# RG-LRU gate matmuls repacked into 64-row halves and moved from the PJ banks to NM and MS

A Trainium2 kernel in raw Bass, reviewed for correctness before it was run.

## The reference

~~~python
import math
import jax, jax.numpy as jnp
from jax import lax
import numpy as np
D_MODEL = 1024
BATCH = 1
SEQ = 512
DEPTH = 1
DEC_BATCH = 1
DEC_SEQ = 32
PAST_LEN = 512
CHUNK = 64
D_LRU = 1024
LRU_BLOCKS = 16
LRU_BW = D_LRU // LRU_BLOCKS
LRU_C = 8.0
CONV_W = 4
M_HEADS = 4
M_HD = 256
D_M = M_HEADS * M_HD
CONV_CH = D_LRU + 2 * D_M
IN_COLS = CONV_CH + 2 * D_M + 2 * M_HEADS + 2 * D_MODEL
N_GROUPS = 4
EXP_PER_GROUP = 4
N_EXPERTS = N_GROUPS * EXP_PER_GROUP
TOP_K_IN_GROUP = 2
D_EXPERT = 512
EPS = 1e-6
kernel_name = "hawk_mlstm_hmoe_streaming_step"
def _rmsnorm(x, g):
    x32 = x.astype(jnp.float32)
    y = x32 * lax.rsqrt(jnp.mean(x32 * x32, axis=-1, keepdims=True) + EPS)
    return (y * g.astype(jnp.float32)).astype(x.dtype)
def _causal_conv(u, prev, w, b):
    L = u.shape[1]
    full = jnp.concatenate([prev.astype(u.dtype), u], axis=1)
    out = full[:, 0:L] * w[0]
    for tap in range(1, CONV_W):
        out = out + full[:, tap:tap + L] * w[tap]
    return out + b, full[:, -(CONV_W - 1):]
def _rg_lru(x, h0, w_r, b_r, w_i, b_i, lam):
    Bn, L, _ = x.shape
    f32 = jnp.float32
    xb = x.reshape(Bn, L, LRU_BLOCKS, LRU_BW)
    r = jax.nn.sigmoid(jnp.einsum('blnc,ncd->blnd', xb, w_r).reshape(Bn, L, D_LRU) + b_r)
    i = jax.nn.sigmoid(jnp.einsum('blnc,ncd->blnd', xb, w_i).reshape(Bn, L, D_LRU) + b_i)
    log_a = -LRU_C * r.astype(f32) * jax.nn.softplus(-lam.astype(f32))
    a = jnp.exp(log_a)
    u = jnp.sqrt(-jnp.expm1(2.0 * log_a)) * (i * x).astype(f32)
    def comb(c1, c2):
        a1, b1 = c1
        a2, b2 = c2
        return a1 * a2, a2 * b1 + b2
    a_cum, b_cum = lax.associative_scan(comb, (a, u), axis=1)
    h = b_cum + a_cum * h0.astype(f32)[:, None]
    return h.astype(x.dtype), h[:, -1]
def _block_len(L):
    if L <= CHUNK:
        return L
    return CHUNK if L % CHUNK == 0 else math.gcd(L, CHUNK)
def _mlstm(q, k, v, i_pre, f_pre, C0, n0, m0):
    Bn, L, H, Dh = q.shape
    T = _block_len(L)
    NC = L // T
    f32 = jnp.float32
    def vec_chunks(a):
        return a.astype(f32).reshape(Bn, NC, T, H, Dh).transpose(1, 0, 3, 2, 4)
    def gate_chunks(a):
        return a.astype(f32).reshape(Bn, NC, T, H).transpose(1, 0, 3, 2)
    qc = vec_chunks(q)
    kc = vec_chunks(k) * (Dh ** -0.5)
    vc = vec_chunks(v)
    ic = gate_chunks(i_pre)
    lfc = gate_chunks(jax.nn.log_sigmoid(f_pre.astype(f32)))
    tri = jnp.tril(jnp.ones((T, T), dtype=bool))
    def step(carry, inp):
        C, n, m = carry
        qb, kb, vb, ib, lf = inp
        b = jnp.cumsum(lf, axis=-1)
        dlog = b[..., :, None] - b[..., None, :] + ib[..., None, :]
        dlog = jnp.where(tri, dlog, -jnp.inf)
        m_inter = b + m[..., None]
        m_t = jnp.maximum(m_inter, jnp.max(dlog, axis=-1))
        s = jnp.einsum('bhtd,bhsd->bhts', qb, kb) * jnp.exp(dlog - m_t[..., None])
        inter = jnp.exp(m_inter - m_t)
        num = jnp.einsum('bhts,bhsd->bhtd', s, vb) + inter[..., None] * jnp.einsum('bhvk,bhtk->bhtv', C, qb)
        den = jnp.sum(s, axis=-1) + inter * jnp.einsum('bhk,bhtk->bht', n, qb)
        h = num / jnp.maximum(jnp.abs(den), jnp.exp(-m_t))[..., None]
        bT = b[..., -1]
        m_new = m_t[..., -1]
        wk = jnp.exp(bT[..., None] - b + ib - m_new[..., None])
        decay = jnp.exp(bT + m - m_new)
        C_new = decay[..., None, None] * C + jnp.einsum('bhtv,bhtk->bhvk', vb * wk[..., None], kb)
        n_new = decay[..., None] * n + jnp.einsum('bht,bhtk->bhk', wk, kb)
        return (C_new, n_new, m_new), h
    (C, n, m), hs = lax.scan(step, (C0.astype(f32), n0.astype(f32), m0.astype(f32)),
                             (qc, kc, vc, ic, lfc))
    h = hs.transpose(1, 0, 3, 2, 4).reshape(Bn, L, H, Dh)
    return h, C, n, m
def _hmoe(x, w_group, b_group, w_erouter, b_erouter, w_gate, w_up, w_down):
    Bn, L, D = x.shape
    t = x.reshape(-1, D)
    f32 = jnp.float32
    gl = (t @ w_group + b_group).astype(f32)
    gp = jax.nn.softmax(gl, axis=-1)
    _, g_idx = lax.top_k(gl, 1)
    p_g = jnp.take_along_axis(gp, g_idx, axis=-1)
    el = (jnp.einsum('nd,gde->nge', t, w_erouter) + b_erouter).astype(f32)
    el_sel = jnp.take_along_axis(el, g_idx[:, :, None], axis=1)[:, 0]
    top_v, top_i = lax.top_k(el_sel, TOP_K_IN_GROUP)
    w2 = jax.nn.softmax(top_v, axis=-1) * p_g
    expert_id = g_idx * EXP_PER_GROUP + top_i
    combine = jnp.sum(jax.nn.one_hot(expert_id, N_EXPERTS, dtype=f32) * w2[..., None], axis=1)
    combine = combine.astype(x.dtype)
    out = jnp.zeros_like(t)
    for e in range(N_EXPERTS):
        hid = jax.nn.silu(t @ w_gate[e]) * (t @ w_up[e])
        out = out + combine[:, e:e + 1] * (hid @ w_down[e])
    return out.reshape(Bn, L, D)
def _layer(x, conv_prev, h0, C0, n0, m0, p):
    (g_mix, w_in, b_igate, b_fgate, conv_w, conv_b, lru_wr, lru_br, lru_wi, lru_bi, lru_lambda,
     m_gn, w_pa, w_pb, w_out, g_ffn, w_group, b_group, w_erouter, b_erouter,
     w_gate, w_up, w_down) = p
    Bn, L, _ = x.shape
    xn = _rmsnorm(x, g_mix)
    z = xn @ w_in
    c0 = CONV_CH
    v = z[..., c0:c0 + D_M]
    o = z[..., c0 + D_M:c0 + 2 * D_M]
    off = c0 + 2 * D_M
    i_pre = z[..., off:off + M_HEADS] + b_igate
    f_pre = z[..., off + M_HEADS:off + 2 * M_HEADS] + b_fgate
    off2 = off + 2 * M_HEADS
    g_a = z[..., off2:off2 + D_MODEL]
    g_b = z[..., off2 + D_MODEL:]
    conv_out, conv_state = _causal_conv(z[..., :c0], conv_prev, conv_w, conv_b)
    lru_y, h_last = _rg_lru(conv_out[..., :D_LRU], h0, lru_wr, lru_br, lru_wi, lru_bi, lru_lambda)
    qk = jax.nn.silu(conv_out[..., D_LRU:])
    q = qk[..., :D_M].reshape(Bn, L, M_HEADS, M_HD)
    k = qk[..., D_M:].reshape(Bn, L, M_HEADS, M_HD)
    hm, C, n, m = _mlstm(q, k, v.reshape(Bn, L, M_HEADS, M_HD), i_pre, f_pre, C0, n0, m0)
    hm = hm * lax.rsqrt(jnp.mean(hm * hm, axis=-1, keepdims=True) + EPS)
    m_y = (hm.reshape(Bn, L, D_M) * m_gn.astype(jnp.float32)).astype(x.dtype) * jax.nn.sigmoid(o)
    merged = jax.nn.sigmoid(g_a) * (lru_y @ w_pa) + jax.nn.sigmoid(g_b) * (m_y @ w_pb)
    x = x + merged @ w_out
    x = x + _hmoe(_rmsnorm(x, g_ffn), w_group, b_group, w_erouter, b_erouter, w_gate, w_up, w_down)
    dt = x.dtype
    return x, (conv_state.astype(dt), h_last.astype(dt), C.astype(dt), n.astype(dt), m.astype(dt))
def _trunk(x, conv0, h00, C00, n00, m00, params, g_final):
    convs, hs, Cs, ns, ms = [], [], [], [], []
    for l in range(DEPTH):
        p = [a[l] for a in params]
        x, (cs, hl, C, n, m) = _layer(x, conv0[l], h00[l], C00[l], n00[l], m00[l], p)
        convs.append(cs); hs.append(hl); Cs.append(C); ns.append(n); ms.append(m)
    y = _rmsnorm(x, g_final)
    return y, jnp.stack(convs), jnp.stack(hs), jnp.stack(Cs), jnp.stack(ns), jnp.stack(ms)
def setup_inputs(seed: int = 0) -> dict:
    key = jax.random.key(seed)
    ks = jax.random.split(key, 40)
    f32 = jnp.float32
    def nrm(k, shape, scale):
        return jax.random.normal(k, shape, f32) * scale
    u = jax.random.uniform(ks[15], (DEPTH, D_LRU), f32, 0.9, 0.999)
    s = u ** (1.0 / LRU_C)
    lru_lambda = jnp.log(s) - jnp.log1p(-s)
    return {
        "x_prompt": nrm(ks[0], (BATCH, SEQ, D_MODEL), 1.0),
        "x_sample": nrm(ks[1], (DEC_BATCH, DEC_SEQ, D_MODEL), 1.0),
        "state_conv": nrm(ks[2], (DEPTH, DEC_BATCH, CONV_W - 1, CONV_CH), 1.0),
        "state_lru": nrm(ks[3], (DEPTH, DEC_BATCH, D_LRU), 0.5),
        "state_mlstm_C": nrm(ks[4], (DEPTH, DEC_BATCH, M_HEADS, M_HD, M_HD), 0.05),
        "state_mlstm_n": jnp.abs(nrm(ks[5], (DEPTH, DEC_BATCH, M_HEADS, M_HD), 0.1)),
        "state_mlstm_m": nrm(ks[6], (DEPTH, DEC_BATCH, M_HEADS), 0.5),
        "g_mix": 1.0 + nrm(ks[7], (DEPTH, D_MODEL), 0.02),
        "w_in": nrm(ks[8], (DEPTH, D_MODEL, IN_COLS), D_MODEL ** -0.5),
        "b_igate": nrm(ks[9], (DEPTH, M_HEADS), 0.1),
        "b_fgate": jnp.linspace(3.0, 6.0, M_HEADS, dtype=f32)[None] + nrm(ks[10], (DEPTH, M_HEADS), 0.1),
        "conv_w": nrm(ks[11], (DEPTH, CONV_W, CONV_CH), CONV_W ** -0.5),
        "conv_b": nrm(ks[12], (DEPTH, CONV_CH), 0.01),
        "lru_wr": nrm(ks[13], (DEPTH, LRU_BLOCKS, LRU_BW, LRU_BW), LRU_BW ** -0.5),
        "lru_br": nrm(ks[14], (DEPTH, D_LRU), 0.01),
        "lru_wi": nrm(ks[16], (DEPTH, LRU_BLOCKS, LRU_BW, LRU_BW), LRU_BW ** -0.5),
        "lru_bi": nrm(ks[17], (DEPTH, D_LRU), 0.01),
        "lru_lambda": lru_lambda,
        "m_gn": 1.0 + nrm(ks[18], (DEPTH, D_M), 0.02),
        "w_pa": nrm(ks[19], (DEPTH, D_LRU, D_MODEL), D_LRU ** -0.5),
        "w_pb": nrm(ks[20], (DEPTH, D_M, D_MODEL), D_M ** -0.5),
        "w_out": nrm(ks[21], (DEPTH, D_MODEL, D_MODEL), D_MODEL ** -0.5),
        "g_ffn": 1.0 + nrm(ks[22], (DEPTH, D_MODEL), 0.02),
        "w_group": nrm(ks[23], (DEPTH, D_MODEL, N_GROUPS), D_MODEL ** -0.5),
        "b_group": nrm(ks[24], (DEPTH, N_GROUPS), 0.01),
        "w_erouter": nrm(ks[25], (DEPTH, N_GROUPS, D_MODEL, EXP_PER_GROUP), D_MODEL ** -0.5),
        "b_erouter": nrm(ks[26], (DEPTH, N_GROUPS, EXP_PER_GROUP), 0.01),
        "w_gate": nrm(ks[27], (DEPTH, N_EXPERTS, D_MODEL, D_EXPERT), D_MODEL ** -0.5),
        "w_up": nrm(ks[28], (DEPTH, N_EXPERTS, D_MODEL, D_EXPERT), D_MODEL ** -0.5),
        "w_down": nrm(ks[29], (DEPTH, N_EXPERTS, D_EXPERT, D_MODEL), D_EXPERT ** -0.5),
        "g_final": 1.0 + nrm(ks[30], (D_MODEL,), 0.02),
    }
def reference(x_prompt, x_sample, state_conv, state_lru, state_mlstm_C, state_mlstm_n, state_mlstm_m,
              g_mix, w_in, b_igate, b_fgate, conv_w, conv_b, lru_wr, lru_br, lru_wi, lru_bi, lru_lambda,
              m_gn, w_pa, w_pb, w_out, g_ffn, w_group, b_group, w_erouter, b_erouter,
              w_gate, w_up, w_down, g_final):
    params = (g_mix, w_in, b_igate, b_fgate, conv_w, conv_b, lru_wr, lru_br, lru_wi, lru_bi, lru_lambda,
              m_gn, w_pa, w_pb, w_out, g_ffn, w_group, b_group, w_erouter, b_erouter,
              w_gate, w_up, w_down)
    dt = x_prompt.dtype
    Bp = x_prompt.shape[0]
    zc = jnp.zeros((DEPTH, Bp, CONV_W - 1, CONV_CH), dt)
    zh = jnp.zeros((DEPTH, Bp, D_LRU), dt)
    zC = jnp.zeros((DEPTH, Bp, M_HEADS, M_HD, M_HD), dt)
    zn = jnp.zeros((DEPTH, Bp, M_HEADS, M_HD), dt)
    zm = jnp.zeros((DEPTH, Bp, M_HEADS), dt)
    y_prompt, p_conv, p_lru, p_C, p_n, p_m = _trunk(x_prompt, zc, zh, zC, zn, zm, params, g_final)
    y_sample, s_conv, s_lru, s_C, s_n, s_m = _trunk(x_sample, state_conv, state_lru, state_mlstm_C,
                                                    state_mlstm_n, state_mlstm_m, params, g_final)
    return (y_prompt, y_sample, p_conv, p_lru, p_C, p_n, p_m, s_conv, s_lru, s_C, s_n, s_m)
_drawn_inputs = setup_inputs
def setup_inputs(seed=0):
    import zlib
    import numpy as np
    out = dict(_drawn_inputs(seed))
    spreads = {}
    factors = {'lru_br': 21.959,
     'lru_bi': 8.0,
     'm_gn': 15.573,
     'b_group': 21.807,
     'b_erouter': 37.21,
     'g_final': 7.529,
     'g_ffn': 4.177}
    for name, (base, spread) in spreads.items():
        noise = np.random.default_rng([zlib.crc32(name.encode()), seed]).standard_normal(out[name].shape)
        drawn = base * np.exp(spread * noise) if base else spread * noise
        out[name] = __import__('jax').numpy.asarray(drawn.astype(out[name].dtype))
    for name, factor in factors.items():
        out[name] = (out[name] * factor).astype(out[name].dtype)
    return out
~~~

## The kernel before

This version passed the check below.

Parts that the change does not touch are left out, as marked.

~~~python
from contextlib import ExitStack, contextmanager
import concourse.bass as bass
from concourse import mybir
P = 128
F32 = mybir.dt.float32
F32R = mybir.dt.float32r
BF16 = mybir.dt.bfloat16
I32 = mybir.dt.int32
U32 = mybir.dt.uint32
ALU = mybir.AluOpType
ACT = mybir.ActivationFunctionType
AX = mybir.AxisListType
ds = bass.ds
class Steps:
    def __init__(self, eng, sem):
        self.eng, self.sem, self.base, self.n = eng, sem, 0, 0
    def do(self, ins):
        self.n += 1
        ins.then_inc(self.sem, 1)
    def wait(self):
        self.eng.wait_ge(self.sem, self.base + self.n)
    def link(self, ins):
# ... lines 23 to 37 left out
):
    D = x_prompt.shape[2]
    LP, LS = x_prompt.shape[1], x_sample.shape[1]
    N = LP + LS
    HB = N // 2
    KT = D // P
    JP = LP // P
    J = JP + 1
    H, HD = state_mlstm_C.shape[2], state_mlstm_C.shape[3]
    CT = HD // P
    CONV = conv_w.shape[2]
    NCT = CONV // P
    TAPS = conv_w.shape[1]
    PAD = TAPS - 1
    LN_ = LP + PAD + LS + 1
    S0 = LP + PAD
    CIN = LN_ + PAD
    NG, EG = w_erouter.shape[1], w_erouter.shape[3]
    NE, F = w_gate.shape[1], w_gate.shape[3]
    FT = F // P
    NR = NG + NG * EG
    EXTRA = (2 * N) // P
    TILES = NE + EXTRA
    TAB = TILES + 2
    EPS = 1e-6
    LRU_C = 8.0
# ... lines 64 to 66 left out
    wpb = w_pb[0].rearrange("(k p) n -> p k n", p=P)
    wout = w_out[0].rearrange("(k p) n -> p k n", p=P)
    C_Q, C_K = D, D + H * HD
    C_V = CONV
    C_O = CONV + H * HD
    C_I = CONV + 2 * H * HD
    C_F = C_I + H
    C_A = C_F + H
    C_B = C_A + D
    GROUPS = [C_Q, C_Q + P, C_K, C_K + P, 0, P, C_V, C_V + P, C_O, C_O + P]
    NGR = len(GROUPS)
    RS = NGR // 2
    PJ_A0, PJ_B0, PJ_LOOP, PJ_HEAD = 2, 6, 16, 14
    PART_B = (4, 5, 6, 7, 10, 11)
    MS_HEAD, MS_PRE = 16, 14
    MS_COLS = 12
    MC = KT // 2
    with ExitStack() as ctx:
        def sem(name):
            return ctx.enter_context(nc.semaphore(name))
        def dram(name, shape, dt):
            return nc.dram_tensor(name, shape, dt, kind="Internal").ap()
        t_dram = dram("t_rows", [N, D], F32)
        y_dram = dram("expert_rows", [TILES * P, D], F32)
        rows_dram = dram("gate_rows", [2 * H * N + H * LS], F32)
        size = [0]
# ... lines 93 to 109 left out
        rounded = ctx.enter_context(nc.sbuf_tensor("MEM_R", [P, size[0]], F32R))
# ... lines 111 to 152 left out
        cout = at("cout", 2, CT, HD)
        nout = at("nout", 2, HD)
        og = at("og", CT, N)
        rs = at("rs", 2, N)
        ksum = at("nout", 2, HD)
        qs = at("qs", CT, LS)
        n0rep = at("n0rep", CT, P)
        n0row = at("n0row", HD)[0:1]
        out_rows = at("sel", 3, P)
        ident, ones, tri = at("ident", P), at("ones", P), at("tri", P)
        sel = at("sel", H, P)
        v1, v2, v1t, v2t = at("v1", P), at("v2", P), at("v1t", P), at("v2t", P)
        bd = at("bd", CT, 2, P)
        gcol = at("cols", J, 2 * H)
        cstate = at("cstate", 2, PAD, NCT)
        lst = at("lst", 2, KT)
        x_in = at("lru", J, D)
        gm_row = at("q", D)[0:1]
        bsig = xc
        row = {n: at("tmp", N, plus=m * N)[0:H] for m, n in enumerate(["i", "lf", "b"])}
        f_rows, f_abs = (at("tmp", N, plus=m * N)[32:32 + H] for m in range(2))
        row |= {n: at("og", N, plus=m * N)[0:H] for m, n in enumerate(["g", "M"])}
        row |= {n: at("v", N, plus=m * N)[0:H] for m, n in enumerate(["mt", "t1"])}
        row |= {n: at("rs", N, plus=m * N)[0:H] for m, n in enumerate(["wk", "ex"])}
        inter_row = at("nout", LS)[0:H]
# ... lines 178 to 213 left out
        CH = MC * F
# ... lines 215 to 225 left out
        T = late(0, J, D)
# ... lines 227 to 251 left out
        NX = TAB - NE
# ... lines 253 to 260 left out
        AA = bf_words[:, bf0:bf0 + (J + 1) * NE].rearrange("p (j n) -> p j n", j=J + 1)
# ... lines 262 to 279 left out
        fin = T
        PJ = ctx.enter_context(nc.psum_tensor("PJ", [P, 4, 512], F32))
        MS = ctx.enter_context(nc.psum_tensor("MS", [P, 2, 512], F32))
        NM = ctx.enter_context(nc.psum_tensor("NM", [P, 2, 512], F32))
        vec_in, small_in, consts = sem("vec_in"), sem("small_in"), sem("consts")
        x_in_landed = [sem(f"x_in_landed{j}") for j in range(J)]
        raw_in = [sem(f"raw_in{n}") for n in range(RS)]
        hi_done, lo_done = sem("hi_done"), sem("lo_done")
        c0_in, bd_in, head_out = sem("c0_in"), sem("bd_in"), sem("head_out")
        small_out, rows_zeroed, waits_passed = sem("small_out"), sem("rows_zeroed"), sem("waits_passed")
        ms_full, ms_free, pj_full, pj_free = sem("ms_full"), sem("ms_free"), sem("pj_full"), sem("pj_free")
        nm_full, nm_free = sem("nm_full"), sem("nm_free")
        steps_v, steps_a, steps_p = sem("steps_v"), sem("steps_a"), sem("steps_p")
        x_root, xn_ready, xh_ready, x_split = sem("x_root"), sem("xn_ready"), sem("xh_ready"), sem("x_split")
        gmix_in, gmix_spread, v_turned = sem("gmix_in"), sem("gmix_spread"), sem("v_turned")
        lam_log, f_log, cl_ready = sem("lam_log"), sem("f_log"), sem("cl_ready")
        rows_scanned, rows_ready = sem("rows_scanned"), sem("rows_ready")
        rows_out, rows_back, gcol_ready = sem("rows_out"), sem("rows_back"), sem("gcol_ready")
        dist_ready, dexp_ready, masked = sem("dist_ready"), sem("dexp_ready"), sem("masked")
        conv_done, sig_ready, silu_done = sem("conv_done"), sem("sig_ready"), sem("silu_done")
        decay_ready, poly_ready, root_ready, lru_done = sem("decay_ready"), sem("poly_ready"), sem("root_ready"), sem("lru_done")
        sq_ready, rms_root, my_done = sem("sq_ready"), sem("rms_root"), sem("my_done")
        dsum_ready, ksum_ready, sq_summed = sem("dsum_ready"), sem("ksum_ready"), sem("sq_summed")
        branch_hi, last_states, rows_copied = sem("branch_hi"), sem("last_states"), sem("rows_copied")
        branch_split = [sem(f"branch_split{m}") for m in range(2)]
# ... lines 305 to 315 left out
            [sem(f"chunk_{what}{c}") for c in range(6)] for what in ("in", "hi", "lo", "used"))
        xg_in, xT_full, xT_hi, xgT_ready = sem("xg_in"), sem("xT_full"), sem("xT_hi"), sem("xgT_ready")
        sg_ready, gs_ready, hid_ready, hT_full, hT_hi, hidT_ready = (
            sem(n) for n in ("sg_ready", "gs_ready", "hid_ready", "hT_full", "hT_hi", "hidT_ready"))
        y_ready, y_out, moe_done = sem("y_ready"), sem("y_out"), sem("moe_done")
        last_full, last_copied = sem("last_full"), sem("last_copied")
        ya_in = [sem(f"ya_in{j}") for j in range(J)]
        sum_ready, sum_squares, fin_root, fin_out = (
            sem(n) for n in ("sum_ready", "sum_squares", "fin_root", "fin_out"))
        fin_ready = [sem(f"fin_ready{j}") for j in range(J)]
        rows_of = [P] * JP + [LS]
        CONSTS, LATE_CONSTS = [0], [0]
        NCONST, NLATE = 12, 13
        ORDER = [JP] + list(range(JP))
        HALF = D // 2
        V_HEAD = 62
        FIN_SETS = (range(0, 3), range(3, J))
        NCT2 = D // P
        NPJ, NMS = PJ_LOOP + (H - 1) * PJ_HEAD, MS_PRE + H * MS_HEAD
        W_MIX = 1 + H * NGR
        W_OUT = W_MIX + 4 * NCT2
        THREE = ((0, 0), (1, 0), (0, 1))
        def tok(j):
            return slice(P * j, P * j + rows_of[j])
        def part_a(hd):
            return PJ_A0 if isinstance(hd, int) and hd == 0 else hd * PJ_HEAD + (PJ_LOOP - PJ_HEAD)
        def part_b(hd):
            return hd * PJ_HEAD + PJ_B0
        def use_of(hd, g):
# ... lines 345 to 357 left out
        out_low = NM[LS:2 * LS, 1, :]
        def await_step(eng, semaphore, value):
            eng.wait_ge(semaphore, value)
            eng.sem_inc(waits_passed, 1)
# ... lines 362 to 367 left out
        def _(sp):
            def group(cols, w_slot):
                sp.dma_start(raw[w_slot], win[:, :, cols]).then_inc(raw_in[w_slot], 16)
            for j in range(J):
                src = x_prompt[0, tok(j), :] if j < JP else x_sample[0]
# ... lines 373 to 386 left out
            for cols, c0_ in ((slice(0, 32), C_I), (slice(32, P), C_F)):
                sp.dma_start(raw[RS - 1][:, :, cols], win[:, :, c0_:c0_ + cols.stop - cols.start]).then_inc(raw_in[RS - 1], 16)
            for dst, src in ((b_i, b_igate[0]), (b_f, b_fgate[0]), (m0, state_mlstm_m[0, 0])):
                sp.dma_start(dst, src.rearrange("(h a) -> h a", a=1)).then_inc(small_in, 16)
            def load_group(hd, g, wait=True):
                if wait:
                    await_step(sp, pj_full, group_used(hd, g - RS) if g >= RS else group_used(hd - 1, g - RS + NGR))
                group(ds(GROUPS[g] + hd * CT * P, P), g % RS)
            def load_gates(hd):
                for m, w in enumerate((lru_wr, lru_wi)):
                    for half in range(2):
                        blocks = w[0].rearrange("(h c f) p d -> h f p c d", c=CT, f=2)
                        side = slice(64 * half, 64 * half + 64)
                        sp.dma_start(bd[side, :, m, side], blocks[ds(hd, 1), half].rearrange("a p c d -> p (a c) d"))\
                            .then_inc(bd_in, 16)
            def load_state(hd):
                sp.dma_start(c0, state_mlstm_C[0, 0, ds(hd, 1)].rearrange("a (c p) k -> p (a c) k", p=P)).then_inc(c0_in, 16)
                sp.dma_start(n0row, state_mlstm_n[0, 0, ds(hd, 1)]).then_inc(c0_in, 16)
            def store_state(hd, evicted=14):
                await_step(sp, ms_free, hd * MS_HEAD + (MS_PRE + 2 + evicted))
                for m, (dC, dn) in enumerate(((p_C, p_n), (s_C, s_n))):
                    sp.dma_start(dC[0, 0, ds(hd, 1)].rearrange("a (c p) k -> p (a c) k", p=P), cout[:, m]).then_inc(head_out, 16)
                    sp.dma_start(dn[0, 0, ds(hd, 1)], nout[0:1, m, :]).then_inc(head_out, 16)
            for g in range(RS - 1):
                load_group(0, g, wait=False)
            sp.wait_ge(consts, NCONST)
            load_gates(0)
            load_state(0)
            for m in range(NE, TILES):
                sp.dma_start(y_dram[m * P:(m + 1) * P, :], zeros).then_inc(rows_zeroed, 16)
            sp.wait_ge(pj_full, PJ_A0)
            load_group(0, RS - 1, wait=False)
            for g in range(RS, NGR):
                load_group(0, g)
            for g in range(RS - 2):
                load_group(1, g)
            def head_loads(hd, ahead):
                for g in range(RS - 2, NGR):
                    load_group(hd, g)
                    if g == RS - 1:
                        await_step(sp, pj_full, hd * PJ_HEAD + (PJ_B0 - PJ_HEAD + 10))
                        load_gates(hd)
                    if g == 7:
                        store_state(hd - 1)
                        load_state(hd)
                if ahead:
                    for g in range(RS - 2):
                        load_group(hd + 1, g)
            with sp.Fori(1, H - 1) as hd:
                head_loads(hd, True)
            head_loads(H - 1, False)
            def chunk(c, e):
                w, half = (w_gate, w_up, w_down)[c // 2], c % 2
# ... lines 440 to 445 left out
            for m in range(4):
                sp.wait_ge(pj_full, group_used(H - 1, RS + m))
                load_mix(0, m)
            sp.wait_ge(mix_full, 1)
            load_mix(1, 0)
            store_state(H - 1, MS_HEAD)
            def mix_loads(n):
                for m in (1, 2, 3):
                    await_step(sp, mix_full, n * 4 + (m - 3))
                    load_mix(n, m)
            for m in (1, 2, 3):
                await_step(sp, mix_full, m + 1 + (m == 3))
                load_mix(1, m)
            sp.wait_ge(mix_full, 5)
            load_mix(2, 0)
            with sp.Fori(2, NCT2 - 1) as n:
                mix_loads(n)
                await_step(sp, mix_full, n * 4 + 1)
                load_mix(n + 1, 0)
            mix_loads(NCT2 - 1)
# ... lines 466 to 491 left out
            def loads(cs, tile, e):
                for c in cs:
                    await_step(sp, chunk_lo[c], tile)
                    chunk(c, e)
            loads(range(4), 2, 2)
# ... lines 497 to 514 left out
        def _(pool):
            st = Steps(pool, steps_p)
            tt = pool.tensor_tensor
            def const(ins):
                CONSTS[0] += 1
                ins.then_inc(consts, 1)
            def then(ins):
                const(ins)
                pool.wait_ge(consts, CONSTS[0])
            const(pool.memset(ssq, 0.0))
            const(pool.memset(eps, EPS))
            const(pool.memset(ones, 1.0))
            then(pool.memset(ident, 0.0))
            const(pool.affine_select(out=ident, in_=ident, compare_op=ALU.not_equal, fill=1.0, base=0,
                                     pattern=[[-1, P]], channel_multiplier=1))
            const(pool.memset(zeros, 0.0))
            const(pool.memset(at("xpad", P - LS, mem=rounded).bitcast(F32), 0.0))
            const(pool.memset(cin, 0.0))
            const(pool.memset(bd, 0.0))
            then(pool.memset(sel, 1.0))
            const(pool.affine_select(out=tri, in_=ones, compare_op=ALU.is_gt, fill=0.0, base=0,
                                     pattern=[[1, P]], channel_multiplier=-1))
            const(pool.affine_select(out=sel, in_=sel, compare_op=ALU.is_equal, fill=0.0, base=0,
                                     pattern=[[1, H], [0, P]], channel_multiplier=-1))
            def low(w, slot):
                await_step(pool, hi_done, w + 1)
                hi, lo = hl[slot]
                tt(lo, raw[slot], hi.bitcast(F32), ALU.subtract).then_inc(lo_done, 1)
            def low_group(hd, g):
                low(hd * NGR + (1 + g), g % RS)
            def masks(hd):
                for j in range(J):
                    await_step(pool, dexp_ready, hd * J + (j + 1))
                    d = dp[:, j, P * j:P * j + P] if j < JP else dp[0:LS, j, 0:LS]
                    pool.affine_select(out=d, in_=d, compare_op=ALU.is_ge, fill=0.0, base=0,
# ... lines 550 to 607 left out
            def gather(col):
                pool.tensor_copy(idcur[:, 0:1], ids[:, ds(col, 1)]).then_inc(steps_p, 1)
                await_step(pool, steps_p, col - 1)
                gather_rows(idcur[:, 0:1])
            pool.wait_ge(route_ready, 1)
# ... lines 613 to 616 left out
            def stage(i):
                await_step(pool, xT_full, i + 2)
                gather(i + 2)
            stage(0)
# ... lines 621 to 634 left out
        def _(act):
# ... lines 636 to 639 left out
            X_BATCHES = (range(0, 2), range(2, J))
            for batch in X_BATCHES:
# ... lines 642 to 645 left out
                cols = slice(batch[0], batch[-1] + 1)
                act.activation(rstd[:, cols], ssq[:, cols], ACT.Sqrt, bias=eps, scale=1.0 / D).then_inc(x_root, 1)
            def high(slot, arrived):
                act.wait_ge(raw_in[slot], arrived)
                act.copy(hl[slot][0], raw[slot]).then_inc(hi_done, 1)
            def high_group(hd, g):
                high(g % RS, landed(hd + g // NGR, g % NGR) if g >= NGR else landed(hd, g))
            act.wait_ge(consts, NCONST)
            for j in range(J):
                n = rows_of[j]
# ... lines 656 to 667 left out
            st.link(act.activation(ltmp, ltmp, ACT.Exp, scale=-1.0))
            act.activation(ltmp, ltmp, ACT.Ln, bias=ones[:, 0:1]).then_inc(lam_log, 1)
            act.wait_ge(small_in, 48)
            high_group(0, 1)
            act.wait_ge(pj_full, PJ_A0)
            gates_of = PJ[:, 2:4, 0:HB]
            st.do(act.activation(f_rows.rearrange("p (a n) -> p a n", a=2), gates_of[32:32 + H], ACT.Identity, bias=b_f))
            act.activation(row["i"].rearrange("p (a n) -> p a n", a=2), gates_of[0:H], ACT.Identity, bias=b_i).then_inc(pj_free, 1)
            st.wait()
            st.link(act.activation(f_abs, f_rows, ACT.Abs))
            st.link(act.activation(f_abs, f_abs, ACT.Exp, scale=-1.0))
            act.activation(f_abs, f_abs, ACT.Ln, bias=ones[32:32 + H, 0:1]).then_inc(f_log, 1)
            high_group(0, 2)
            def bank(use):
                act.wait_ge(pj_full, use + 1)
            def emptied(ins):
                ins.then_inc(pj_free, 1)
            def pj(u):
                return PJ[:, 2 * (u % 2):2 * (u % 2) + 2, :]
            def to_conv(hd, t):
# ... lines 688 to 696 left out
            def sigmoid_qk(hd, s):
                act.wait_ge(conv_done, hd * 6 + (s + 3))
                act.wait_ge(silu_done, hd * 4 + (s + 1))
                act.activation(bsig[:, s % 2, :], (q, k)[s // 2][:, s % 2, :], ACT.Sigmoid).then_inc(sig_ready, 1)
            def weights_exp(hd):
                for j in range(J):
# ... lines 703 to 705 left out
            def squares(hd):
                act.wait_ge(nm_full, hd + 1)
                act.wait_ge(ms_free, hd * MS_HEAD + (MS_PRE + 2 + 11))
                act.activation(sq[:, :, 0:LP], NM[:, :, 0:LP], ACT.Square)
                act.activation(sq[:, :, LP:N], m_y[:, ds(hd * CT, CT), LP:N], ACT.Square).then_inc(sq_ready, 1)
            def head_root(hd, evicted=MS_HEAD):
                act.wait_ge(ms_free, hd * MS_HEAD + (MS_PRE + 2 + evicted))
                act.activation(rs[:, 0, 0:N], rs[:, 1, 0:N], ACT.Sqrt).then_inc(rms_root, 1)
            def second_part(hd, inputs=(4, 5)):
# ... lines 715 to 722 left out
                if isinstance(hd, int) and hd == 0:
                    for s in range(2):
                        act.wait_ge(ms_full, MS_COLS + s + 1)
                        st.do(act.copy(gcol[:, 0:JP, s * H:(s + 1) * H], MS[:, s, 0:JP * H].rearrange("p (j h) -> p j h", j=JP)))
                        act.copy(gcol[0:LS, JP, s * H:(s + 1) * H], MS[0:LS, s, JP * H:J * H]).then_inc(gcol_ready, 1)
                    act.wait_ge(gcol_ready, 2)
                    st.wait()
                    act.sem_inc(ms_free, 2)
                    act.wait_ge(silu_done, 6)
                else:
                    act.wait_ge(my_done, hd)
                act.wait_ge(cl_ready, 1)
                def gates(c):
                    for m, name in enumerate(("br", "bi")):
                        bank(part_b(hd) + 4 + 4 * c + m)
                        emptied(act.activation(ri[c][:, m, :].rearrange("p (a n) -> p a n", a=2), pj(m)[:, :, 0:LN_ // 2], ACT.Sigmoid,
                                               bias=v2t[:, ds(hd * CT + (V2C[name] + c), 1)]))
                def decay(c):
                    act.wait_ge(pj_free, part_b(hd) + (2 + 4 + 4 * c + 1))
                    if c:
                        act.wait_ge(lru_done, hd * CT + c)
                    scale = cl[:, ds(hd * CT + c, 1)]
                    act.activation(tmp[:, 2, :], ri[c][:, 0, :], ACT.Exp, scale=scale)
                    act.activation(tmp[:, 3, :], ri[c][:, 0, :], ACT.Tanh, scale=scale).then_inc(decay_ready, 1)
                def root(c):
                    act.wait_ge(poly_ready, hd * CT + (c + 1))
                    act.activation(tmp[:, 3, :], ri[c][:, 0, :], ACT.Sqrt, scale=-1.0).then_inc(root_ready, 1)
                gates(0)
                decay(0)
                high_group(hd, 10)
                root(0)
                for m in range(CT):
                    high_group(hd, 11 + m)
                    bank(part_b(hd) + 6 + m)
                    emptied(act.activation(og[:, m, :].rearrange("p (a n) -> p a n", a=2), pj(m)[:, :, 0:HB], ACT.Sigmoid))
                gates(1)
                decay(1)
                root(1)
            to_conv(0, 0)
            to_conv(0, 1)
            act.wait_ge(rows_scanned, 1)
            st.do(act.activation(row["wk"][:, 0:LP], row["g"][:, 0:LP], ACT.Exp, bias=neg_last[:, 0:1]))
            st.do(act.activation(row["wk"][:, LP:N], row["g"][:, LP:N], ACT.Exp, bias=neg_last[:, 1:2]))
            st.do(act.activation(row["ex"], row["mt"], ACT.Exp, scale=-1.0))
            act.activation(inter_row, row["M"][:, LP:N], ACT.Exp, bias=m0, scale=-1.0).then_inc(rows_ready, 1)
            act.wait_ge(rows_ready, 1)
            st.wait()
# ... lines 770 to 802 left out
            def gate(n, m):
                high_mix(n, m + 3)
                act.wait_ge(mix_full, n * 4 + (m + 1))
                if not (isinstance(n, int) and n == 0):
                    act.wait_ge(mul_done, n * 2 + (m - 1))
                act.activation(sig2[m].rearrange("p (a n) -> p a n", a=2), pj(m)[:, :, 0:HB], ACT.Sigmoid).then_inc(sig_done, 1)
            gate(0, 0)
            squares(H - 1)
# ... lines 811 to 823 left out
            for c in range(1, 8):
                high(out_slot(c), out_landed(c))
                if c == 4:
                    act.activation(warm, eps, ACT.Sqrt)
            act.wait_ge(late_consts, NLATE)
            act.wait_ge(merged_split, NCT2 + 1)
            def x2_square(u, half):
# ... lines 831 to 833 left out
                if half * J + u:
                    act.wait_ge(x2_squares, half * J + u)
                act.activation(x2_junk[0:n], x2[0:n, j, cols], ACT.Square, accum_out=ssqp[0:n, j, half:half + 1]).then_inc(x2_squares, 1)
            def turned_x2(u, half):
                n = rows_of[ORDER[u]]
# ... lines 839 to 841 left out
                act.copy(tT[:, u % 2, half * HALF:(half + 1) * HALF].rearrange("p (m n) -> p m n", m=4)[:, :, 0:n],
                         MS[:, half, :].rearrange("p (m n) -> p m n", m=4)[:, :, 0:n]).then_inc(tT_ready[half], 1)
            def finish_x2(u):
                j = ORDER[u]
# ... lines 846 to 848 left out
                act.wait_ge(x2_squares, J + u + 1)
                act.activation(rstd[0:n, j:j + 1], ssqp[0:n, j, 1:2], ACT.Sqrt, bias=half_ms[0:n, j:j + 1], scale=1.0 / D).then_inc(x2_root, 1)
                turned_x2(u, 1)
                act.wait_ge(t_mul, u + 1)
# ... lines 853 to 869 left out
            def turned_rows(n):
                act.wait_ge(xT_full, n)
                act.copy(xgT[0].rearrange("p k n -> p (k n)"), MS.rearrange("p a n -> p (a n)")).then_inc(xT_hi, 1)
            def result(i):
                act.wait_ge(chunk_used[5], i)
                await_step(act, y_out, i * 16)
                act.copy(yt, PJ[:, 2:4, :].rearrange("p a n -> p (a n)")).then_inc(y_ready, 1)
                act.wait_ge(y_ready, i)
                act.dma_start(y_dram[ds(i * P - P, P), :], yt).then_inc(y_out, 16)
            def gate(i):
                act.wait_ge(chunk_used[1], i + 1)
                act.activation(sg, PJ[:, 0, :], ACT.Sigmoid).then_inc(sg_ready, 1)
            def turned_hidden(i):
                act.wait_ge(hT_full, i + 1)
                act.copy(hidT[0].rearrange("p f n -> p (f n)"), NM[:, 0, :]).then_inc(hT_hi, 1)
            act.sem_inc(y_out, 16)
            turned_rows(1)
# ... lines 887 to 918 left out
            for c in (4, 5):
                act.wait_ge(chunk_in[c], last * 16 + 16)
                await_step(act, chunk_used[c - 4], last + 1)
                act.copy(last_hl[c - 4][0], moe_raw[c]).then_inc(chunk_hi[c], 1)
            act.wait_ge(hT_full, last + 1)
            act.copy(last_hT[0].rearrange("p f n -> p (f n)"), NM[:, 0, :]).then_inc(hT_hi, 1)
            result(last)
            act.wait_ge(chunk_lo[0], last + 1)
            for half in range(2):
                cols = slice(512 * half, 512 * half + 512)
                act.wait_ge(last_full, half + 1)
                act.copy(last_rows[:, cols], PJ[:, half, :]).then_inc(last_copied, 1)
                act.wait_ge(last_copied, half + 1)
                act.dma_start(y_dram[ds(last * P, P), cols], last_rows[:, cols]).then_inc(y_out, 16)
            await_step(act, y_out, last * 16 + 48)
            act.sem_inc(moe_done, 1)
            for group in FIN_SETS:
# ... lines 936 to 941 left out
                act.wait_ge(sum_squares, group[-1] + 1)
                act.activation(rstd[:, cols], ssq[:, cols], ACT.Sqrt, bias=eps, scale=1.0 / D).then_inc(fin_root, 1)
        @block.tensor
        def _(pe):
            pe.wait_ge(consts, NCONST)
            def ms_use(n, hd=None):
                pe.wait_ge(ms_free, n + 1 if hd is None else hd * MS_HEAD + (MS_PRE + n + 1))
                return MS[:, n % 2, :]
            def filled(ins):
                ins.then_inc(ms_full, 1)
            def pj(u):
                return PJ[:, 2 * (u % 2):2 * (u % 2) + 2, :]
            pe.wait_ge(gmix_in, 16)
# ... lines 955 to 976 left out
            def project(hd, g):
                u = use_of(hd, g)
                pe.wait_ge(pj_free, u + 1)
                b = pj(g)
                columns(b, g % RS, hd * NGR + (1 + g), (xh, xl), pj_full)
            def values(hd):
                pe.wait_ge(lo_done, hd * NGR + (1 + 7 + 1))
                pe.wait_ge(pj_free, use_of(hd, 6) + 1)
                for j in range(J):
                    if j == JP:
                        pe.wait_ge(pj_free, use_of(hd, 7) + 1)
                    out = pj(j // JP)[:, (j % JP) // 2, (j % 2) * HD:(j % 2 + 1) * HD]
                    for kt in range(KT):
                        last = three_passes(pe, out, lambda a: xflat[a][:, kt * N + P * j:kt * N + P * (j + 1)],
                                            lambda a: hl_values[a][:, :, kt, :], kt == 0, kt == KT - 1)
                    if j >= JP - 1:
                        last.then_inc(pj_full, 1)
            pe.wait_ge(pj_free, PJ_A0)
            columns(pj(1), RS - 1, 0, (xh, xl), pj_full)
            def second_part(hd):
                project(hd, 4)
                project(hd, 5)
                values(hd)
                if isinstance(hd, int) and hd == 0:
                    gate_columns()
                await_step(pe, bd_in, hd * 64 + 64)
                for c in range(CT):
                    pe.wait_ge(conv_done, hd * 6 + (2 + 5 + c))
                    for m in range(2):
                        pe.wait_ge(pj_free, part_b(hd) + (4 + 4 * c + m + 1))
                        b = pj(m)
                        for half in range(2):
                            last = pe.matmul(b[:, half, 0:LN_ // 2], bd[:, c, m, :], xc[:, c, half * (LN_ // 2):(half + 1) * (LN_ // 2)],
                                             start=True, stop=True)
                        last.then_inc(pj_full, 1)
                    if c == 0:
                        project(hd, 8)
                        project(hd, 9)
            def gate_columns():
                pe.wait_ge(rows_ready, 1)
                for s, src in enumerate((row["g"], row["wk"])):
                    b = ms_use(MS_COLS + s)
                    for j in range(J):
                        last = pe.transpose(b[0:rows_of[j], j * H:(j + 1) * H], src[:, tok(j)], ident[0:H, 0:H])
                    filled(last)
            def keys_of(j):
                return slice(P * j, P * j + P) if j < JP else slice(S0, S0 + LS)
            def scores(hd):
                pe.wait_ge(c0_in, hd * 32 + 32)
                b = ms_use(0, hd)
                for kt in range(CT):
                    for vt in range(CT):
                        last = pe.transpose(b[:, kt * HD + vt * P:kt * HD + (vt + 1) * P], c0[:, vt, kt * P:(kt + 1) * P], ident)
                filled(last)
                pe.wait_ge(silu_done, hd * 4 + 6)
                for j in range(J):
                    b = ms_use(1 + j, hd)
                    quer = slice(P * j, LP) if j < JP else keys_of(j)
                    n = quer.stop - quer.start
                    for ct in range(CT):
                        last = pe.matmul(b[0:rows_of[j], 0:n], k[:, ct, keys_of(j)], q[:, ct, quer], start=ct == 0, stop=ct == CT - 1)
                    filled(last)
# ... lines 1039 to 1044 left out
            def numerators(hd):
# ... lines 1046 to 1048 left out
                filled(pe.matmul(b[:, P:LP], ones, dsum, start=True, stop=True))
                pe.wait_ge(nm_free, hd + 1)
                for c in range(CT):
                    for j in range(JP):
# ... lines 1053 to 1094 left out
            def mix(n, m):
                operand = ((xh, xl), (xh, xl), *branch)[m]
                columns(pj(m), m, n * 4 + (W_MIX + m), operand, mix_full)
            pe.wait_ge(pj_free, NPJ + 2)
            mix(0, 0)
            scores(H - 1)
# ... lines 1101 to 1130 left out
            def out_pass(u, kt, half):
# ... lines 1132 to 1141 left out
                return three_passes(pe, out_bank(j), lambda a: merged_p[a][:, kt, tok(j)],
                                    lambda a: hl[out_slot(c)][a].rearrange("p k n -> p (k n)")[:, cols], kt == 0, kt == KT - 1)
            pe.wait_ge(nm_free, H + 1)
            for kt in range(KT):
                pe.wait_ge(merged_split, kt + 2)
# ... lines 1147 to 1153 left out
                if kt in (1, 3, 5):
                    last.then_inc(wo_used, 1)
            pe.wait_ge(ms_free, NMS + 1 + 2)
            pe.wait_ge(late_consts, NLATE)
            pe.matmul(NM[:, 0, 0:J * NR], ident, lg.rearrange("p j n -> p (j n)"), start=True, stop=False)
            def turn_x2(u, half):
# ... lines 1160 to 1216 left out
            def turn_rows(n):
                await_step(pe, xg_in, n * 16)
                for half in range(2):
                    for m in range(4):
# ... lines 1221 to 1269 left out
            for half in range(2):
                for c in (4, 5):
                    await_step(pe, chunk_lo[c], last + 1)
                    for m in range(FT // 2):
                        f = (c % 2) * (FT // 2) + m
# ... lines 1275 to 1278 left out
        def _(dve):
# ... lines 1280 to 1288 left out
            dve.sem_inc(merged_split, 1)
            dve.wait_ge(consts, NCONST)
            def emptied(ins):
                ins.then_inc(ms_free, 1)
            def refine(steps, rows, cols):
                r, s, m = rstd[rows, cols], newt[rows, cols], ssq[rows, cols]
                steps.link(dve.reciprocal(r, r))
# ... lines 1296 to 1300 left out
            def normalise(j):
                n = rows_of[j]
                x = x_in[0:n, j, :].rearrange("p (a n) -> p a n", a=2)
                stt(x, x, rstd[0:n, j:j + 1], NM[0:n, :, :], ALU.mult, ALU.mult).then_inc(xn_ready, 1)
            def rest_of_x(j):
                n = rows_of[j]
# ... lines 1307 to 1331 left out
            emptied(dve.tensor_copy(v2t[:, 0:V2R], MS[:, 1, 0:V2R]))
            dve.wait_ge(ms_free, 2 + 2 * J + 2)
            dve.sem_inc(v_turned, 1)
            dve.wait_ge(hi_done, 1)
# ... lines 1336 to 1347 left out
            st.wait()
            dve.wait_ge(pj_free, PJ_A0 + 2)
            st.link(tt(row["g"], row["i"], row["b"], ALU.subtract))
            dve.wait_ge(small_in, 48)
# ... lines 1352 to 1355 left out
            for m, t in enumerate((LP - 1, N - 1)):
                st.do(dve.tensor_copy(mout[:, m:m + 1], row["mt"][:, t:t + 1]))
                last = ts(neg_last[:, m:m + 1], row["M"][:, t:t + 1], -1.0, None, ALU.mult)
                st.do(last) if m == 0 else last.then_inc(rows_scanned, 1)
            def misc(hd, u):
                dve.wait_ge(ms_full, hd * MS_HEAD + (MS_PRE + u + 1))
                return MS[:, u % 2, :]
            def line(x):
                return x.rearrange("p a n -> p (a n)")
            def low(w, slot):
                await_step(dve, hi_done, w + 1)
                tt(hl[slot][1], raw[slot], hl[slot][0].bitcast(F32), ALU.subtract).then_inc(lo_done, 1)
            def distances(hd):
# ... lines 1369 to 1616 left out
            L = st.link
# ... lines 1618 to 1781 left out
_INS = ['x_prompt', 'x_sample', 'state_conv', 'state_lru', 'state_mlstm_C', 'state_mlstm_n', 'state_mlstm_m',
# ... lines 1783 to 1785 left out
_OUTS = [(1, 512, 1024), (1, 32, 1024), (1, 1, 3, 3072), (1, 1, 1024), (1, 1, 4, 256, 256), (1, 1, 4, 256), (1, 1, 4),
         (1, 1, 3, 3072), (1, 1, 1024), (1, 1, 4, 256, 256), (1, 1, 4, 256), (1, 1, 4)]
def kernel(**inputs):
# ... lines 1789 to 1794 left out
    for name in _INS:
        a = _np.ascontiguousarray(inputs[name])
        arrays[f"in_{name}_dram"] = a
        args.append(nc.dram_tensor(f"in_{name}_dram", a.shape, _mybir.dt.from_np(a.dtype), kind="ExternalInput").ap())
    for i, shape in enumerate(_OUTS):
        args.append(nc.dram_tensor(f"out_{i}_dram", shape, _mybir.dt.float32, kind="ExternalOutput").ap())
# ... lines 1801 to 1804 left out
~~~

## The change

The recurrence and input gates use 64-wide weight blocks, so the change drops the zero-padded block-diagonal weights. It stores the two gates' blocks side by side: each 64-partition half of `bd` holds both gates for its own 64 channels. Each half then runs as a K=64, M=128 matmul, the lower half into NM and the upper into MS. ScalarE picks the r and i rows out of the two results. PJ loses four uses per head, the memset of `bd` goes away, and the semaphores `gates_full` and `gates_read` order the new traffic.

~~~diff
--- before.py
+++ after.py
@@ -75,10 +75,10 @@
     C_B = C_A + D
     GROUPS = [C_Q, C_Q + P, C_K, C_K + P, 0, P, C_V, C_V + P, C_O, C_O + P]
     NGR = len(GROUPS)
     RS = NGR // 2
-    PJ_A0, PJ_B0, PJ_LOOP, PJ_HEAD = 2, 6, 16, 14
-    PART_B = (4, 5, 6, 7, 10, 11)
+    PJ_A0, PJ_B0, PJ_LOOP, PJ_HEAD = 2, 6, 12, 10
+    PART_B = (4, 5, 6, 7, 8, 9)
     MS_HEAD, MS_PRE = 16, 14
     MS_COLS = 12
     MC = KT // 2
     with ExitStack() as ctx:
@@ -161,9 +161,9 @@
         out_rows = at("sel", 3, P)
         ident, ones, tri = at("ident", P), at("ones", P), at("tri", P)
         sel = at("sel", H, P)
         v1, v2, v1t, v2t = at("v1", P), at("v2", P), at("v1t", P), at("v2t", P)
-        bd = at("bd", CT, 2, P)
+        bd = at("bd", CT, P)
         gcol = at("cols", J, 2 * H)
         cstate = at("cstate", 2, PAD, NCT)
         lst = at("lst", 2, KT)
         x_in = at("lru", J, D)
@@ -288,8 +288,9 @@
         c0_in, bd_in, head_out = sem("c0_in"), sem("bd_in"), sem("head_out")
         small_out, rows_zeroed, waits_passed = sem("small_out"), sem("rows_zeroed"), sem("waits_passed")
         ms_full, ms_free, pj_full, pj_free = sem("ms_full"), sem("ms_free"), sem("pj_full"), sem("pj_free")
         nm_full, nm_free = sem("nm_full"), sem("nm_free")
+        gates_full, gates_read = sem("gates_full"), sem("gates_read")
         steps_v, steps_a, steps_p = sem("steps_v"), sem("steps_a"), sem("steps_p")
         x_root, xn_ready, xh_ready, x_split = sem("x_root"), sem("xn_ready"), sem("xh_ready"), sem("x_split")
         gmix_in, gmix_spread, v_turned = sem("gmix_in"), sem("gmix_spread"), sem("v_turned")
         lam_log, f_log, cl_ready = sem("lam_log"), sem("f_log"), sem("cl_ready")
@@ -324,9 +325,9 @@
             sem(n) for n in ("sum_ready", "sum_squares", "fin_root", "fin_out"))
         fin_ready = [sem(f"fin_ready{j}") for j in range(J)]
         rows_of = [P] * JP + [LS]
         CONSTS, LATE_CONSTS = [0], [0]
-        NCONST, NLATE = 12, 13
+        NCONST, NLATE = 11, 13
         ORDER = [JP] + list(range(JP))
         HALF = D // 2
         V_HEAD = 62
         FIN_SETS = (range(0, 3), range(3, J))
@@ -395,10 +396,10 @@
             def load_gates(hd):
                 for m, w in enumerate((lru_wr, lru_wi)):
                     for half in range(2):
                         blocks = w[0].rearrange("(h c f) p d -> h f p c d", c=CT, f=2)
-                        side = slice(64 * half, 64 * half + 64)
-                        sp.dma_start(bd[side, :, m, side], blocks[ds(hd, 1), half].rearrange("a p c d -> p (a c) d"))\
+                        side, cols = (slice(64 * s, 64 * s + 64) for s in (half, m ^ half))
+                        sp.dma_start(bd[side, :, cols], blocks[ds(hd, 1), half].rearrange("a p c d -> p (a c) d"))\
                             .then_inc(bd_in, 16)
             def load_state(hd):
                 sp.dma_start(c0, state_mlstm_C[0, 0, ds(hd, 1)].rearrange("a (c p) k -> p (a c) k", p=P)).then_inc(c0_in, 16)
                 sp.dma_start(n0row, state_mlstm_n[0, 0, ds(hd, 1)]).then_inc(c0_in, 16)
@@ -423,9 +424,9 @@
             def head_loads(hd, ahead):
                 for g in range(RS - 2, NGR):
                     load_group(hd, g)
                     if g == RS - 1:
-                        await_step(sp, pj_full, hd * PJ_HEAD + (PJ_B0 - PJ_HEAD + 10))
+                        await_step(sp, gates_full, hd * 2 * CT)
                         load_gates(hd)
                     if g == 7:
                         store_state(hd - 1)
                         load_state(hd)
@@ -529,9 +530,8 @@
                                      pattern=[[-1, P]], channel_multiplier=1))
             const(pool.memset(zeros, 0.0))
             const(pool.memset(at("xpad", P - LS, mem=rounded).bitcast(F32), 0.0))
             const(pool.memset(cin, 0.0))
-            const(pool.memset(bd, 0.0))
             then(pool.memset(sel, 1.0))
             const(pool.affine_select(out=tri, in_=ones, compare_op=ALU.is_gt, fill=0.0, base=0,
                                      pattern=[[1, P]], channel_multiplier=-1))
             const(pool.affine_select(out=sel, in_=sel, compare_op=ALU.is_equal, fill=0.0, base=0,
@@ -732,14 +732,16 @@
                 else:
                     act.wait_ge(my_done, hd)
                 act.wait_ge(cl_ready, 1)
                 def gates(c):
-                    for m, name in enumerate(("br", "bi")):
-                        bank(part_b(hd) + 4 + 4 * c + m)
-                        emptied(act.activation(ri[c][:, m, :].rearrange("p (a n) -> p a n", a=2), pj(m)[:, :, 0:LN_ // 2], ACT.Sigmoid,
-                                               bias=v2t[:, ds(hd * CT + (V2C[name] + c), 1)]))
+                    sides = slice(0, 64), slice(64, P)
+                    for n, name in enumerate(("br", "bi")):
+                        for m, b in enumerate((NM, MS)):
+                            act.wait_ge(gates_full, hd * 2 * CT + (2 * c + m + 1))
+                            act.activation(ri[c][sides[m], n, :].rearrange("p (a n) -> p a n", a=2), b[sides[m ^ n], :, 0:LN_ // 2],
+                                           ACT.Sigmoid, bias=v2t[sides[m], ds(hd * CT + (V2C[name] + c), 1)]).then_inc(gates_read, 1)
                 def decay(c):
-                    act.wait_ge(pj_free, part_b(hd) + (2 + 4 + 4 * c + 1))
+                    act.wait_ge(gates_read, hd * 4 * CT + (4 * c + 2))
                     if c:
                         act.wait_ge(lru_done, hd * CT + c)
                     scale = cl[:, ds(hd * CT + c, 1)]
                     act.activation(tmp[:, 2, :], ri[c][:, 0, :], ACT.Exp, scale=scale)
@@ -752,9 +754,9 @@
                 high_group(hd, 10)
                 root(0)
                 for m in range(CT):
                     high_group(hd, 11 + m)
-                    bank(part_b(hd) + 6 + m)
+                    bank(part_b(hd) + 4 + m)
                     emptied(act.activation(og[:, m, :].rearrange("p (a n) -> p a n", a=2), pj(m)[:, :, 0:HB], ACT.Sigmoid))
                 gates(1)
                 decay(1)
                 root(1)
@@ -1001,15 +1003,19 @@
                     gate_columns()
                 await_step(pe, bd_in, hd * 64 + 64)
                 for c in range(CT):
                     pe.wait_ge(conv_done, hd * 6 + (2 + 5 + c))
-                    for m in range(2):
-                        pe.wait_ge(pj_free, part_b(hd) + (4 + 4 * c + m + 1))
-                        b = pj(m)
-                        for half in range(2):
-                            last = pe.matmul(b[:, half, 0:LN_ // 2], bd[:, c, m, :], xc[:, c, half * (LN_ // 2):(half + 1) * (LN_ // 2)],
-                                             start=True, stop=True)
-                        last.then_inc(pj_full, 1)
+                    if c:
+                        pe.wait_ge(gates_read, hd * 4 * CT + 4 * c)
+                    else:
+                        pe.wait_ge(nm_free, hd + 1)
+                        pe.wait_ge(ms_free, hd * MS_HEAD + (MS_PRE + 2))
+                    for half in range(2):
+                        for b, side in ((NM, slice(0, 64)), (MS, slice(64, P))):
+                            last = pe.matmul(b[:, half, 0:LN_ // 2], bd[side, c, :],
+                                             xc[side, c, half * (LN_ // 2):(half + 1) * (LN_ // 2)], start=True, stop=True)
+                            if half:
+                                last.then_inc(gates_full, 1)
                     if c == 0:
                         project(hd, 8)
                         project(hd, 9)
             def gate_columns():
@@ -1022,8 +1028,9 @@
             def keys_of(j):
                 return slice(P * j, P * j + P) if j < JP else slice(S0, S0 + LS)
             def scores(hd):
                 pe.wait_ge(c0_in, hd * 32 + 32)
+                pe.wait_ge(gates_read, hd * 4 * CT + 4 * CT)
                 b = ms_use(0, hd)
                 for kt in range(CT):
                     for vt in range(CT):
                         last = pe.transpose(b[:, kt * HD + vt * P:kt * HD + (vt + 1) * P], c0[:, vt, kt * P:(kt + 1) * P], ident)
~~~

## The check

The check is the build for the chip, then a run in the instruction-level simulator with its race detector on. The run must end, and the outputs must be finite and agree with the reference within bounds. The ways it can end:

A. it passes
B. a data race: two accesses to the same memory (SBUF, PSUM or DRAM) that nothing orders, a PSUM bank conflict among them
C. a semaphore race: a wait that different increments can meet, or an increment or clear that is not ordered with a wait and can change what the wait sees
D. deadlock or hang: instructions wait on each other for ever, whether the build finds the cycle, the simulator stops, or the run times out
E. NaN or inf turns up in an output or on the way
F. wrong values: finite, but they differ from the reference by more than the check allows
G. a read of memory that was never written or still holds another tile's data, or an access out of bounds
H. the build refuses the kernel: no space, an operand or instruction that the hardware rules do not allow, or a check of the builder such as low-precision accumulation
I. the chip stops the program with an error

## The review, before the run

**Weight layout.** `for s in (half, m ^ half)` puts r of half 0 at rows 0–63, cols 0–63 and i of half 0 at rows 0–63, cols 64–127. For half 1, r goes to cols 64–127 and i to cols 0–63. All four 64×64 quadrants are written for both `c`, so removing the memset leaves no unwritten byte.

NM therefore holds r (rows 0–63) and i (rows 64–127) of channels 0–63. MS holds i (rows 0–63) and r (rows 64–127) of channels 64–127. ACT reads `b[sides[m ^ n]]` into `ri[c][sides[m], n, :]`; all four (m, n) pairs match. The bias follows the output channels, `v2t[sides[m], ...]`, which is right.

**Constants.** Twelve `const`/`then` calls become eleven, and NCONST is 11. `then(pool.memset(sel, 1.0))` still covers `ones` before `tri`.

**PJ numbering.** Part A takes 4 uses and part B takes 6 (conv 0–1, values 2–3, output gate 4–5). So PJ_HEAD = 10, PJ_LOOP = 6 + 6 = 12, and PART_B ends in 8, 9. `bank(part_b(hd) + 4 + m)` agrees. Parity holds: part_b is even, and groups 8 and 9 land in `pj(0)` and `pj(1)`. Head hd covers uses 10hd+2 to 10hd+11, and NPJ = 42.

The output-gate frees come after `root(0)`, hence after `poly_ready` on DVE. They cannot stand in for a late free of the values banks.

**gates_full.** PE adds 2 per `c`, 4 per head. ACT waits for 4hd+2c+m+1. The first increment comes on NM's second half, so both NM banks are complete by then. SP waits for 4hd before reloading `bd`, so every matmul of the previous head has read it. `bd_in` stays at 64 per head.

**gates_read.** ACT adds 4 per `c`, 8 per head. `decay` waits for 8hd+4c+2, exactly the two r writes. The i writes complete before `decay_ready`, which is the same in-order ACT reliance as before. PE waits for 8hd+4 before overwriting with c=1, and for 8hd+8 at the top of `scores`. That last wait also protects NM, because `numerators` follows `scores`.

**NM and MS on entry.** `nm_free >= hd+1` is the guard `numerators` already used. `ms_free >= 16hd+16` means every earlier MS use is evicted. For head 0 that is 14 uses plus the initial 2, with ACT's `sem_inc(ms_free, 2)` after the gate columns supplying the last two.

**Deadlock.** This is where the new waits bite, since PE now needs the whole previous head drained before c=0. ACT already waits `my_done >= hd` before `gates(0)`, and that depends on the previous head's root sums. SP's `store_state(hd-1)` needs 14 evictions before group 8 loads. For `hd` >= 1, nothing in `second_part` issues older MS work, so those uses must precede it on PE. The DVE order and the increment site of `nm_free` are not shown; this is the place that deserves the least trust.

**xc reuse.** `bsig` aliases `xc`, but ACT writes it only after its own `gates_full` wait for c=1, which implies PE has finished reading.

**Bank conflicts.** The two row tiles write different banks in the order NM0, MS0, NM1, MS1. The Trainium skill's PSUM page says different row tiles must not access one bank at once; adjacent matmuls here never share one. ACT reads NM only once PE has moved on to MS.

**Build rules.** Each output is 274 fp32 columns, within one bank. Operands start at partition 0 or 64 with 64 rows, and `bd` and `xc` match. The i gate reads PSUM from one half and writes the other, with the bias on the output's half. The Trainium skill's VectorE page lists a start-partition refusal only for certain Vector ops with SBUF inputs, so this ACT form should build.

**Numerics.** Only zero products are removed.

Chances: A 86%, B 3%, C 2%, D 4%, E 0.5%, F 1.5%, G 0.5%, H 2%, I 0.5%.

Forecast: A

## The result

The version passed the check. It also gave the right result on a Trainium2 chip.

## Which parts matter

Each of these was run through the same check:

- the change without its part at lines 427 to 533 (from `await_step(sp, pj_full, hd * PJ_HEAD + (PJ_B0 - PJ_HEAD + 10))`) of the kernel before: passed the check
- the change without its part at lines 736 to 756 (from `for m, name in enumerate(("br", "bi")):`) of the kernel before: read memory that it had not written, or went out of bounds ("RuntimeError: Attempt to read data for psum tensor PJ (id: 1) accessed memory that's partially uninitialized")
- the change without its part at lines 1005 to 1026 (from `for m in range(2):`) of the kernel before: was refused by the build ("IndexError: too many indices for AP: access pattern is 3-dimensional, but 4 were indexed /   line 1803, in kernel: hawk_mlstm_hmoe_kernel(nc, *args) /   line 946, in hawk_mlstm_hmoe_kernel: @block.tensor")

## Why

The rewrite holds because three things agree: the block layout, the renumbered PJ uses, and the two new semaphores that guard NM and MS.

**Layout.** `for s in (half, m ^ half)` fills all four 64×64 quadrants of `bd` for each `c`. The removed memset therefore leaves nothing unwritten. NM receives r in rows 0–63 and i in rows 64–127 for channels 0–63. MS receives i first and r second for channels 64–127. `b[sides[m ^ n], :, 0:LN_ // 2]` selects the right half in all four cases. Using `sides[m]` there would have read r for both gates, and `sides[n]` would have swapped the gates of the upper 64 channels. By the code, either would give finite, wrong values.

**Entry to NM and MS.** `ms_use(n)` waits for n + 1, so MS starts with two credits. The wait `hd * MS_HEAD + (MS_PRE + 2)` is 16hd + 16, which means all 16hd + 14 earlier uses have been evicted. The gates fill both MS banks. Calling `ms_use(0, hd)` instead would have asked for 16hd + 15 and left one earlier use possibly unread. For head 0 the last two credits come from `act.sem_inc(ms_free, 2)`, which stands before `gates(0)` in ACT order. PE fills those gate columns before it waits. NM is entered under `nm_free >= hd + 1`, the wait that `numerators` already had.

**Reuse.** ACT raises `gates_read` by 4 per `c`, 8 per head. PE waits for 8hd + 4 before `c = 1` and for 8hd + 8 in `scores`, ahead of the next MS write. `decay` waits for 8hd + 4c + 2. The loop over `n` puts the two r writes first, and `decay` reads only `ri[c][:, 0, :]`. The four outputs of one `c` lie in four separate banks, so row tiles that overlap do not share one.

**Runs with a part left out.** With the ACT part reverted, the run stopped on a read of PJ that was "partially uninitialized". The old `gates` reads 0:274 of a PJ bank that no longer receives gate results. A likely reading is that the bank held a 272-column projection; `columns` is not printed, so this is not settled. With the PE part reverted, the build refused the four-index `bd[:, c, m, :]`. These two show that the rest of the change needs the ACT and PE parts.

With lines 427 to 533 reverted, the version still passed. That part holds SP's wait and the `bd` memset. Under PJ_HEAD = 10 the old wait becomes 10hd + 6. By `part_a`, that is the first four uses of head hd, beyond the 10hd + 2 uses that precede them. If PE runs those four after the previous head's gates, as the numbering suggests, the old wait is merely later than `gates_full >= 4hd`. It did not block in the passing run either; groups 0 to 3, which those four uses take, are issued before it. The restored memset is the ninth of twelve constants. It is complete at 11, since `then(pool.memset(sel, 1.0))` makes Pool wait for the first ten. So this part is not needed to pass the check. With twelve constants, though, a wait at 11 no longer covers the last `affine_select`.

**Not settled.** The DVE order and the place that raises `nm_free` are not printed. The passing run shows that no deadlock arises there, but not by which lines. The slips named above were not run.

## On a chip

A simulator pass by itself leaves open how the silicon treats two row tiles that run together, and an ACT instruction that reads PSUM in one 64-partition half and writes SBUF in the other. The Trainium skill's page on PSUM says row tiles of one mode that write the same bank and quadrant collide, and the code avoids this by using four banks. This version also gave the right result on a Trainium2 chip.

## The review in hindsight

The forecast was right. The deciding step was the count on entry to NM and MS: "`ms_free >= 16hd+16` means every earlier MS use is evicted", with ACT's extra increment supplying head 0's last two credits. The PJ renumbering and the quadrant check on `b[sides[m ^ n]]` closed the other large risks.

One point was put more weakly than the code allows. "Adjacent matmuls here never share one" should read that all four outputs of one `c` lie in different banks, so no pair can share one whatever the overlap.

The remark that the output-gate frees "cannot stand in for a late free of the values banks" rests on ScalarE code that is not printed; the review stated it without that reserve. It did flag the unseen DVE order as the least certain place.

It checked that SP's new wait is sufficient, but did not ask whether the old wait would still be sound under the new numbering. The run without that part shows that it passes.

## What to carry to other kernels

When a producer moves to other PSUM banks, recount every wait that used the old numbering, and check that the entry wait covers every earlier use of all the banks it fills. A wait for one slot of a two-bank rotation is one short when both banks are taken. Move the producer's and the consumer's indexing together: here reverting either side alone stopped the build or the run. When a zeroing memset is dropped, confirm that the loads cover every byte the matmul reads.
